# A change to a kernel

A Trainium2 kernel in Tile. Each change is traced through the code before it is run; then its result is given, and at the end why.

## The inputs

From the reference program:

~~~python
D_MODEL = 1024
BATCH = 1
SEQ = 256
DEPTH = 1
CHUNK = 64
N_MEM = 256
A_HEADS = 8
A_HEAD_DIM = 64
A_WIDTH = A_HEADS * A_HEAD_DIM
DECAY_LORA = 64
AAA_LORA = 64
GATE_LORA = 128
LNX_EPS = 64e-5
B_BLOCKS = 8
B_WIDTH = 512
B_BLOCK_DIM = B_WIDTH // B_BLOCKS
B_CONV = 4
LRU_C = 8.0
X_HEADS = 4
X_HEAD_DIM = D_MODEL // X_HEADS
D_FF = 2816
FFN_CONV = 3
NORM_EPS = 1e-6
RWKV_COLS = 3 * A_WIDTH + DECAY_LORA + AAA_LORA + GATE_LORA
P_IN = RWKV_COLS + 2 * B_WIDTH + 2 * D_MODEL
DEPTH_2 = 2
Q_BLOCK = 128
EPS = 1e-6
NEG_INF = -1e30
ROPE_THETA = 500000.0
RET_THETA = 10000.0
RET_HEADS = 4
RET_DK = 64
RET_DV = 128
MLA_HEADS = 8
MLA_Q_RANK = 256
MLA_KV_RANK = 128
MLA_NOPE = 64
MLA_ROPE = 32
MLA_DV = 64
DIFF_HEADS = 4
DIFF_HD = 64
DIFF_ROT = DIFF_HD // 4
N_BRANCH = 3
BRANCH_WIDTH = 512
CROSS_HEADS = 4
CROSS_HD = D_MODEL // CROSS_HEADS
IN_WIDTH = sum(IN_SPLITS)
_drawn_inputs = setup_inputs
def setup_inputs(seed=0):
    out = dict(first_inputs(seed))
    for name, value in second_inputs(seed + 1).items():
        if name != "x":
            out[name + "_2"] = value
    return out
def setup_inputs(seed=0):
    import zlib
    import numpy as np
    out = dict(_drawn_inputs(seed))
    spreads = {}
    factors = {'k_k': 7.45,
     'lnx_b': 3.18,
     'b_rg_a': 8.0,
     'b_rg_x': 8.0,
     'norm_x_g': 5.622,
     'norm_mem_g': 3.348,
     'ffn_conv_b': 2.949,
     'mla_q_norm_2': 8.0,
     'mla_kv_norm_2': 4.313,
     'diff_lambda_2': 5.016}
    for name, (base, spread) in spreads.items():
        noise = np.random.default_rng([zlib.crc32(name.encode()), seed]).standard_normal(out[name].shape)
        drawn = base * np.exp(spread * noise) if base else spread * noise
        out[name] = __import__('jax').numpy.asarray(drawn.astype(out[name].dtype))
    for name, factor in factors.items():
        out[name] = (out[name] * factor).astype(out[name].dtype)
    return out
~~~

## The kernel

This version passes the check below. Parts that the changes do not touch are left out, as marked.

~~~python
import math
from contextlib import ExitStack
import concourse.bass as bass
import concourse.tile as tile
from concourse import mybir
from concourse._compat import with_exitstack
F32 = mybir.dt.float32
F32R = mybir.dt.float32r
I32 = mybir.dt.int32
AF = mybir.ActivationFunctionType
ALU = mybir.AluOpType
AX = mybir.AxisListType
PSUM = bass.MemoryType.PSUM
D = 1024
KD = 8
T = 256
# ... lines 17 to 22 stand in the diff
LNX_EPS = 64e-5
NEG = -1e30
VEC = [
    ("b_in", 38), ("mu_shift", 14), ("w0", 4), ("a0", 4), ("k_k", 4), ("k_a", 4), ("r_k", 4),
    ("lnx_g", 4), ("lnx_b", 4), ("conv_b_w", 16), ("conv_b_b", 4), ("b_rg_a", 4), ("b_rg_x", 4),
    ("lru_lambda", 4), ("ffn_conv_w", 66), ("ffn_conv_b", 22),
]
VOFF, _o = {}, 0
for _n, _c in VEC:
    VOFF[_n] = _o
    _o += _c
NVEC = _o
TWO_PI, _r = [], 2 * math.pi
for _i in range(3):
    _e = math.floor(math.log2(_r)) - 7
    _p = math.floor(_r / 2.0 ** _e) * 2.0 ** _e
    TWO_PI.append(_p)
    _r -= _p
TWO_PI.append(_r)
# ... lines 42 to 77 left out
class Core:
# ... lines 79 to 88 left out
    def bank(self, tag="p"):
        return self.ps.tile([128, 512], F32, tag=tag, name="b" + tag, bufs=2)
    def wide(self, i):
        return self.ps.tile([128, 1024], F32, tag="a%d" % i, name="a%d" % i, bufs=1)
    def s4(self, shape, dtype=F32, name="s4"):
        return self.sl4.tile(shape, dtype, tag="s4", name=name)
# ... lines 95 to 98 left out
    def pool(self, name, bufs=1, side=None):
        self.uid += 1
        kw = {} if side is None else {"side": side}
        return self.tc.tile_pool(name="%s%d" % (name, self.uid), bufs=bufs, reuse_waits="tile", **kw)
    def mkR(self, pool):
        def R(name, shape, dtype=F32, bufs=None):
            return pool.tile(shape, dtype, tag=name, name=name, bufs=bufs)
        return R
    def phase(self, pool):
        self.R = self.mkR(pool)
        return self.R
    def merge(self, tiles):
        out = []
        for jj, m in enumerate(tiles):
# ... lines 113 to 119 stand in the diff
        for n in names:
# ... lines 121 to 126 stand in the diff
            self.nc.sync.dma_start(out=t, in_=self.a["cst"][:, o:o + c])
            self.cst[n] = t
    def setup(self):
        nc = self.nc
        self.x0 = self.load_x(self.a["x"][0])
        self.load_const(["ident"])
# ... lines 133 to 135 left out
    def split(self, src, h, l):
        first = self.nc.scalar.copy(out=h, in_=src)
        self.nc.vector.tensor_tensor(out=l, in0=src, in1=h.bitcast(F32), op=ALU.subtract)
        return first.ins
    def weights(self, src, a, b, new=None):
        raw = self.wp.tile([128, a, b], F32, tag="raw", name="raw")
        self.nc.sync.dma_start(out=raw, in_=src)
        new = new or self.mkR(self.wp)
        w = Pair(new("wh", [128, a, b], F32R), new("wl", [128, a, b], F32R))
        self.split(raw, w.h, w.l)
        return w
    def wcols(self, src, c0, n, nk=KD):
        v = src.rearrange("(k p) n -> p k n", p=128)
        step = min(nk, 1024 // n)
        out = []
        for k in range(0, nk, step):
            s = min(step, nk - k)
            w = self.weights(v[:, k:k + s, c0:c0 + n], s, n)
            out += [w[:, i, :] for i in range(s)]
        return out
    def mm3(self, out, a, b, start, stop):
        mm = self.nc.tensor.matmul
        mm(out, a.h, b.h, start=start, stop=False, skip_group_check=True)
        mm(out, a.h, b.l, start=False, stop=False, skip_group_check=True)
        mm(out, a.l, b.h, start=False, stop=stop, skip_group_check=True)
    def mm(self, out, a, b, start=True, stop=True):
        self.nc.tensor.matmul(out, a, b, start=start, stop=stop, skip_group_check=True)
    def fm_pair(self, b, name, bufs):
        p = Pair(self.R(name + "h", [128, 2, T], F32R, bufs), self.R(name + "l", [128, 2, T], F32R, bufs))
        self.split(b.rearrange("p (a c) -> p a c", a=2), p.h, p.l)
        return [p[:, 0, :], p[:, 1, :]]
    def proj_fm(self, w, xt, c0=0, n=2, tag="p"):
        b = self.bank(tag)
# ... lines 169 to 184 left out
        for half in range(2):
# ... lines 186 to 213 left out
    def rstd(self, ss, scale, eps, n=1, post=None):
# ... lines 215 to 225 left out
    def rms(self, x, junk, post=1.0, g=None):
        nc = self.nc
        ss = self.small(2, "ss")
        ag = None if g is None else self.s4([128, D], F32, "ag")
# ... lines 230 to 242 left out
    def normed(self, x, g):
        xn = self.s4([128, D], F32, "xn")
        r, _ = self.rms(x, xn)
# ... lines 246 to 250 left out
    def norm_T(self, xs, gsrc, dst=None):
        nc = self.nc
        g = self.gvec(gsrc)
        xt = dst
        for t in range(2):
            xn = self.normed(xs[t], g)
            if xt is None:
                xt = [Pair(self.s4([128, 4, T], F32R, "xth"), self.s4([128, 4, T], F32R, "xtl")) for _ in range(2)]
            for half in range(2):
                b = self.bank("c")
                for j in range(4):
                    k = half * 4 + j
                    nc.tensor.transpose(b[:, j * 128:(j + 1) * 128], xn[:, k * 128:(k + 1) * 128], self.ident)
                d = xt[half][:, :, t * 128:(t + 1) * 128]
                self.last_copy = self.split(b.rearrange("p (k c) -> p k c", k=4), d.h, d.l)
        return [xt[k // 4][:, k % 4, :] for k in range(KD)]
    def residual(self, xs, acc, gsrc=None, scale=1.0):
        nc = self.nc
# ... lines 269 to 275 stand in the diff
                    nc.vector.tensor_tensor(out=x[:, s], in0=acc[t][:, s], in1=xs[t][:, s], op=ALU.add)
            else:
                r, ag = self.rms(acc[t], x, scale, g)
                for h in range(2):
                    s = slice(h * 512, h * 512 + 512)
                    nc.vector.scalar_tensor_tensor(out=x[:, s], in0=ag[:, s], scalar=r, in1=xs[t][:, s],
                                                   op0=ALU.mult, op1=ALU.add)
            out.append(x)
        return out
    def load_x(self, src):
        xs = []
        for t in range(2):
            x = self.s4([128, D], F32, "x")
            self.nc.sync.dma_start(out=x, in_=src[t * 128:(t + 1) * 128, :])
            xs.append(x)
        return xs
    def ffn(self, xs, gsrc, w_in, w_out, hidden, fill=None):
        xt = self.norm_T(xs, gsrc)
# ... lines 294 to 311 left out
    def swiglu_hidden(self, j, bg, bu):
        nc = self.nc
        sg = self.R("sg", [128, 512])
# ... lines 315 to 318 left out
    def vec(self, name, i):
        o = VOFF[name] + i
        return self.vecs[:, o:o + 1]
    def conv_hidden(self, j, bg, bu):
# ... lines 323 to 325 left out
        for i in range(2):
# ... lines 327 to 329 left out
            nc.scalar.activation(out=c[:, i, :], in_=g, func=AF.Identity, scale=w[2],
                                 bias=self.vec("ffn_conv_b", f))
# ... lines 332 to 339 left out
    def mem_T(self, mem, gsrc, R):
        dst = [Pair(R("mth%d" % i, [128, 4, T], F32R), R("mtl%d" % i, [128, 4, T], F32R)) for i in range(2)]
        return self.norm_T(self.load_x(mem), gsrc, dst)
# ... lines 343 to 352 left out
    def softmax_bank(self, v, n, scale, p):
# ... lines 354 to 356 left out
        nm = self.small(n, "nm")
# ... lines 358 to 365 left out
    def cross(self, xs, gx, w_q, w_o, mt, w_kv, raw=(), mid=None):
        nc = self.nc
        R = self.R
        xt = self.norm_T(xs, gx)
        after = self.last_copy
# ... lines 371 to 393 left out
        def values(h):
# ... lines 395 to 401 left out
            b = self.bank("c")
# ... lines 403 to 407 left out
        for i in range(len(raw), 8):
            get(i)
        for h in range(4 + LAG):
            if h < 4:
                for i in (h, 4 + h):
                    if i < len(raw):
# ... lines 414 to 416 left out
                values(h - LAG)
        if mid:
            mid()
        return self.down_all([outs[h][i] for h in range(4) for i in range(2)], w_o)
# ... lines 421 to 432 stand in the diff
        nc.vector.tensor_scalar(out=out[:, :, 0:1], in0=pb[:, :, 0:1], scalar1=-1.0, scalar2=None, op0=ALU.mult)
        for i in range(2):
            nc.vector.scalar_tensor_tensor(out=out[:, i, :], in0=out[:, i, :], scalar=self.vec("mu_shift", f0 + i),
# ... lines 436 to 450 stand in the diff
        kf, rf = F("kf"), F("rf")
        vf = self.R("i3_%d" % hf, [128, 2, 2, T])[:, 0]
# ... lines 453 to 462 stand in the diff
        I = lambda k: self.R("i%d_%d" % (k, hf), [128, 8, 128])
        I2 = lambda k: self.R("i%d_%d" % (k, hf), [128, 2, 2, T])
        W = lambda: self.wide(hf)
        v8 = lambda b: b.rearrange("p (u c) -> p u c", u=8)
        two = lambda b: b.rearrange("p (i c) -> p i c", i=2)
        flat = lambda t: t.rearrange("p i c -> p (i c)")
        js = [2 * hf, 2 * hf + 1]
        units = [(e, p, j) for e in range(2) for p in range(2) for j in range(2)]
# ... lines 471 to 490 stand in the diff
        for i, j in enumerate(js):
            V.tensor_scalar(out=kk[:, i, :], in0=kf[:, i, :], scalar1=vec("k_k", j), scalar2=None, op0=ALU.mult)
        V.tensor_tensor(out=t, in0=kk, in1=kk, op=ALU.mult)
        b = W()
        for i in range(2):
            mm(b[:, i * T:(i + 1) * T], cst["bd"], t[:, i, :])
        V.tensor_scalar(out=m, in0=two(b[:, 0:512]), scalar1=1e-24, scalar2=None, op0=ALU.max)
        S.activation(out=y, in_=m, func=AF.Ln)
        S.activation(out=y, in_=y, func=AF.Exp, scale=-0.5)
        V.tensor_tensor(out=t, in0=y, in1=y, op=ALU.mult)
        V.scalar_tensor_tensor(out=t, in0=t, scalar=-0.5, in1=m, op0=ALU.mult, op1=ALU.mult)
        V.scalar_tensor_tensor(out=y, in0=t, scalar=1.5, in1=y, op0=ALU.add, op1=ALU.mult)
        V.tensor_tensor(out=kk, in0=kk, in1=y, op=ALU.mult)
        ep, en = m, y
        for i in range(2):
            V.tensor_tensor_scan(out=cl[:, i, :], data0=cst["reset"], data1=lw[:, i, :], initial=0.0,
                                 op0=ALU.mult, op1=ALU.add)
        V.tensor_tensor(out=lw, in0=cl, in1=lw, op=ALU.subtract)
        S.activation(out=lw, in_=lw, func=AF.Exp)
        S.activation(out=ep, in_=cl, func=AF.Exp)
        S.activation(out=en, in_=cl, func=AF.Exp, scale=-1.0)
        ar = Rh("ar", [128, 2, 2, 2, 128])
        for p in range(2):
            V.scalar_tensor_tensor(out=ar[:, :, p, 0, :], in0=kk[:, :, tok(p)], scalar=-1.0, in1=lw[:, :, tok(p)],
                                   op0=ALU.mult, op1=ALU.mult)
# ... lines 516 to 526 stand in the diff
        for i, j in enumerate(js):
            V.scalar_tensor_tensor(out=bon[:, i, :], in0=rf[:, i, :], scalar=vec("r_k", j), in1=kf[:, i, :],
                                   op0=ALU.mult, op1=ALU.mult)
        V.tensor_tensor(out=kf, in0=kf, in1=en, op=ALU.mult)
        b = W()
        for i in range(2):
            mm(b[:, i * T:(i + 1) * T], cst["bd"], bon[:, i, :])
        V.tensor_tensor(out=bon, in0=two(b[:, 0:512]), in1=vf, op=ALU.mult)
        anv = Rh("anv", [128, 2, 4, 2, 64])
        tmb = Rh("tmb", [128, 2, 2, 128])
        tmk = Rh("tmk", [128, 2, 2, 128])
        tmv = Rh("tmv", [128, 2, 2, 128])
        for group in (((lambda p: ar[:, :, p, 0, :]), None), ((lambda p: bf[:, :, tok(p)]), tmb)), \
                (((lambda p: kf[:, :, tok(p)]), tmk), ((lambda p: vf[:, :, tok(p)]), tmv)):
            b = W()
            for q, (src, dst) in enumerate(group):
# ... lines 543 to 563 left out
        mt, n = I(0), I(4)
# ... lines 565 to 570 left out
        V.tensor_tensor(out=x, in0=v8(b), in1=lv8(0), op=ALU.mult)
        V.tensor_tensor(out=x, in0=x, in1=idb, op=ALU.add)
# ... lines 573 to 577 left out
        S.copy(out=anv[:, :, :, 1, :].rearrange("p e q c -> p (e q) c"),
               in_=b[:, 0:512].rearrange("p (u c) -> p u c", u=8))
        for lv in range(2, 7):
# ... lines 581 to 596 left out
            else:
                for u in range(8):
                    mm(b[:, uc(u)], y[:, u, :], xt_[:, u, :])
                V.tensor_tensor(out=xt_, in0=v8(b), in1=xt_, op=ALU.add)
        xx = self.R("i1_%d" % hf, [128, 2, 4, 2, 64])
        b = W()
        for u in range(8):
            mm(b[:, uc(u)], xt_[:, u, :], anv_u(u).rearrange("p a c -> p (a c)"))
        for k in range(2):
            S.copy(out=xx[:, k].rearrange("p q e c -> p e q c"),
                   in_=b.rearrange("p (e q a c) -> p e q a c", e=2, q=4, a=2)[:, :, :, k, :])
        rb, rk = I(0), I(4)
        inner(bf, 1, rb)
        inner(kf, 1, rk)
        qp = self.R("i3_%d" % hf, [128, 4, 2, 128])
        b = W()
        for u, (e, p, j) in enumerate(units):
            q = p * 2 + j
            mm(b[rows(e), uc(q)], xx[:, 0, q, e, :], rb[:, u, :])
        V.tensor_tensor(out=qp[:, 0:2], in0=b[:, 0:512].rearrange("p (a j c) -> p a j c", a=2, j=2),
                        in1=ar[:, :, :, 1, :].rearrange("p j a c -> p a j c"), op=ALU.add)
        bdb = cst["bd"].unsqueeze(1).to_broadcast([128, 2, 128])
        idb2 = self.ident.unsqueeze(1).to_broadcast([128, 2, 128])
        pair = lambda r, k, p, j: xx[r, k, p * 2 + j, :, :].rearrange("p e c -> p (e c)")
        st = self.R("anv%d" % hf, [128, 3, 2, 128])
        b = W()
        for q, (p, r) in enumerate(((0, rows(1)), (1, rows(0)))):
            for j in range(2):
                mm(b[:, q * 512 + j * 128:q * 512 + j * 128 + 128], pair(r, 0, p, j), tmb[r, p, j, :])
# ... lines 626 to 656 stand in the diff
        yc = self.R("i2_%d" % hf, [128, 2, 8, 64])
        yc, ys = yc[:, 0], yc[:, 1]
        V.tensor_tensor(out=yc, in0=bv, in1=mu.unsqueeze(2).to_broadcast([128, 8, 64]), op=ALU.subtract)
        S.activation(out=ys, in_=yc, func=AF.Square)
        va = self.small(8, "gva")
        V.tensor_reduce(out=va, in_=ys, axis=AX.X, op=ALU.add)
        rs = self.rstd(va, 1.0 / 64, LNX_EPS, 8)
        V.tensor_tensor(out=yc, in0=yc, in1=rs.unsqueeze(2).to_broadcast([128, 8, 64]), op=ALU.mult)
        b = W()
        for q in range(4):
            nc.tensor.transpose(b[:, uc(q)], yc[:, 2 * q:2 * q + 2, :].rearrange("p h c -> p (h c)"), self.ident)
        z = self.R("i0_%d" % hf, [128, 2, T])
        for i, j in enumerate(js):
            S.activation(out=z[:, i, :].rearrange("p (a c) -> p a c", a=2),
                         in_=b[:, 0:512].rearrange("p (a j c) -> p a j c", a=2, j=2)[:, :, i, :],
                         func=AF.Identity, scale=vec("lnx_g", j), bias=vec("lnx_b", j))
        V.tensor_tensor(out=z, in0=z, in1=bon, op=ALU.add)
        V.tensor_tensor(out=z, in0=z, in1=gf, op=ALU.mult)
# ... lines 675 to 681 stand in the diff
                for i in range(2):
                    self.biased(dst[:, j + i, :], b, i, f0 + j + i, func)
        return px, gy, Pair(self.s4([128, 4, T], F32R, "lhh"), self.s4([128, 4, T], F32R, "lhl"))
    def rglru_consts(self):
        nc, a = self.nc, self.a
        V, S = nc.vector, nc.scalar
        wg = self.s4([128, 2, 4, 128], F32, "wrg")
        nc.gpsimd.memset(wg, 0.0)
        wg = [wg[:, 0], wg[:, 1]]
        for nm, g in zip(("w_rg_a", "w_rg_x"), wg):
            for e in range(2):
                nc.sync.dma_start(out=g[e * 64:(e + 1) * 64, :, e * 64:(e + 1) * 64],
                                  in_=a[nm][0, e::2].rearrange("j i o -> i j o"))
        o = VOFF["lru_lambda"]
        lam = self.vecs[:, o:o + 4]
        e, s, s2, q, ls = [self.keep(4, "ls%d" % i) for i in range(5)]
        V.scalar_tensor_tensor(out=e, in0=lam, scalar=-1.0, in1=lam, op0=ALU.mult, op1=ALU.min)
        S.activation(out=e, in_=e, func=AF.Exp)
        V.tensor_scalar(out=s, in0=e, scalar1=2.0, scalar2=None, op0=ALU.add)
        V.reciprocal(out=s, in_=s)
        V.tensor_tensor(out=s, in0=s, in1=e, op=ALU.mult)
        V.tensor_tensor(out=s2, in0=s, in1=s, op=ALU.mult)
        V.tensor_scalar(out=q, in0=s2, scalar1=2.0 / 17, scalar2=2.0 / 15, op0=ALU.mult, op1=ALU.add)
        for n in (13, 11, 9, 7, 5, 3, 1):
            V.tensor_tensor(out=q, in0=q, in1=s2, op=ALU.mult)
            V.tensor_scalar(out=q, in0=q, scalar1=2.0 / n, scalar2=None, op0=ALU.add)
        V.tensor_tensor(out=q, in0=q, in1=s, op=ALU.mult)
# ... lines 709 to 716 stand in the diff
        V, S = nc.vector, nc.scalar
# ... lines 718 to 740 stand in the diff
            S.activation(out=th, in_=th, func=AF.Exp, scale=-0.5)
            V.tensor_tensor(out=ga, in0=th, in1=th, op=ALU.mult)
# ... lines 743 to 757 stand in the diff
        Rg = self.phase(gate_pool)
        with self.pool("m1") as pool:
            self.phase(pool)
            lora = self.lora(xt)
            krv = [self.rwkv_proj(xt, 0)]
# ... lines 763 to 789 stand in the diff
        return self.residual(self.load_x(a["x"][0]), acc)
    def kv_job(self, mt, w_kv, raw):
        todo = list(enumerate(raw))
        def fill(n):
            for _ in range(min(n, len(todo))):
                i, r = todo.pop(0)
                b = self.kv_chunk(mt, w_kv, i)
                self.nc.scalar.copy(out=r.rearrange("p i c -> p (i c)"), in_=b)
        return fill
    def run(self, out):
        a, nc = self.a, self.nc
        n2 = a["cross_norms_2"]
        side = ExitStack()
        mem = {}
# ... lines 804 to 810 stand in the diff
            mem.update(mt=mt, raw=raw, fill=self.kv_job(mt, a["cross_wkv_2"][l], raw))
        fill = lambda n: mem["fill"](n)
        def start_ffn():
            fill(2)
# ... lines 815 to 825 stand in the diff
        xs = self.final_norm(self.residual(xs, acc), a["norm_final_g"])
        with self.pool("b2") as pool:
            self.load_const(["ret"], pool)
            for l in range(2):
                acc = self.ffn(xs, a["ffn1_norms_2"][l, 0], a["ffn1_w13_2"][l], a["ffn1_w2_2"][l], self.swiglu_hidden,
                               lambda: fill(3))
                xs = self.residual(xs, acc, a["ffn1_norms_2"][l, 1], 0.5)
                acc = self.mix2(l, xs, lambda: fill(6))
                xs = self.residual(xs, acc, a["mix_norms_2"][l, 1])
                with self.pool("cr") as cp:
                    self.phase(cp)
                    acc = self.cross(xs, n2[l, 0], a["cross_wq_2"][l], a["cross_wo_2"][l], mem["mt"],
                                     a["cross_wkv_2"][l], mem["raw"], mid=(lambda: prepare(1)) if l == 0 else None)
                xs = self.residual(xs, acc, n2[l, 1])
                acc = self.ffn(xs, a["ffn2_norms_2"][l, 0], a["ffn2_w13_2"][l], a["ffn2_w2_2"][l], self.swiglu_hidden,
                               (lambda: fill(2)) if l == 0 else None)
                xs = self.residual(xs, acc, a["ffn2_norms_2"][l, 1], 0.5)
        for t in range(2):
            nc.sync.dma_start(out=out[t * 128:(t + 1) * 128, :], in_=xs[t])
        side.close()
    def rope_tables(self):
        nc = self.nc
        V, S = nc.vector, nc.scalar
# ... lines 849 to 852 left out
        V.tensor_copy(out=pf, in_=pos)
# ... lines 854 to 875 left out
        V.tensor_scalar(out=ns, in0=out[1], scalar1=-1.0, scalar2=None, op0=ALU.mult)
        self.cos, self.sin, self.nsin = out[0], out[1], ns
    def rope(self, out, x, n, hw, t, o):
        V = self.nc.vector
# ... lines 880 to 884 left out
        one = [128, n, hw]
        V.tensor_tensor(out=tb[:, :, 0, :], in0=xv[:, :, 1, :], in1=tab(self.nsin).unsqueeze(1).to_broadcast(one), op=ALU.mult)
        V.tensor_tensor(out=tb[:, :, 1, :], in0=xv[:, :, 0, :], in1=tab(self.sin).unsqueeze(1).to_broadcast(one), op=ALU.mult)
        V.tensor_tensor(out=ov, in0=xv, in1=tab(self.cos).unsqueeze(1).unsqueeze(1).to_broadcast(sh), op=ALU.mult)
        V.tensor_tensor(out=ov, in0=ov, in1=tb, op=ALU.add)
# ... lines 890 to 903 left out
    def head_norm(self, b, post):
        nc = self.nc
        o = self.R("pd", [128, 8, 128], bufs=2)
        v = b.rearrange("p (h c) -> p h c", h=8)
        nc.scalar.activation(out=o, in_=v, func=AF.Square)
        ss = self.small(8, "hn")
        nc.vector.tensor_reduce(out=ss, in_=o, axis=AX.X, op=ALU.add)
        r = self.rstd(ss, 1.0 / 128, EPS, 8, post)
        nc.vector.tensor_tensor(out=o, in0=v, in1=r.unsqueeze(2).to_broadcast([128, 8, 128]), op=ALU.mult)
        return o
# ... lines 914 to 918 left out
    def mla_low(self, l, xt):
        nc, a, R = self.nc, self.a, self.R
        V, S = nc.vector, nc.scalar
# ... lines 922 to 924 left out
        bs = self.proj_tm(self.wcols(a["w_in_2"][l], 1536, 416), xt, 416)
        mt = Pair(self.s4([128, 3, T], F32R, "mlh"), self.s4([128, 3, T], F32R, "mll"))
        kr = R("kr", [128, 2, 32])
        for t in range(2):
# ... lines 929 to 938 left out
            b2 = self.bank("c")
# ... lines 940 to 943 left out
    def mla_half(self, l, low, hf):
        a, R = self.a, self.R
        V, S = self.nc.vector, self.nc.scalar
# ... lines 947 to 949 left out
        for q, (nm, w, lo, hi) in enumerate((("mla_wq_b_2", 384, 0, 2), ("mla_wkv_b_2", 512, 2, 3))):
            bs = self.proj_tm(self.wcols(a[nm][l], hf * w, w, hi - lo), m[lo:hi], w)
# ... lines 952 to 967 left out
        V, S, R = self.nc.vector, self.nc.scalar, self.R
# ... lines 969 to 990 left out
    def diff_lam(self, l):
        nc, R = self.nc, self.R
        V, S = nc.vector, nc.scalar
        lp = R("dlp", [128, 4, 64])
        nc.sync.dma_start(out=lp.rearrange("p a c -> p (a c)"),
                          in_=self.a["diff_lambda_2"][l].rearrange("a c -> (a c)").partition_broadcast(128))
        V.tensor_tensor(out=lp[:, 0:2, :], in0=lp[:, 0::2, :], in1=lp[:, 1::2, :], op=ALU.mult)
        le = self.small(2, "le")
        V.tensor_reduce(out=le, in_=lp[:, 0:2, :], axis=AX.X, op=ALU.add)
        S.activation(out=le, in_=le, func=AF.Exp)
        nlam = R("nlam", [128, 1])
        V.tensor_tensor(out=nlam, in0=le[:, 1:2], in1=le[:, 0:1], op=ALU.subtract)
        V.tensor_scalar(out=nlam, in0=nlam, scalar1=-self.lam_init(l), scalar2=None, op0=ALU.add)
# ... lines 1004 to 1007 left out
        S = self.nc.scalar
# ... lines 1009 to 1022 left out
    def tokens(self, src, c0, xt):
        vt = self.s4([128, 2, 512], F32, "vt")
        bs = self.proj_tm(self.wcols(src, c0, 512), xt, 512)
# ... lines 1026 to 1028 left out
    def diff_att(self, l, ft, vt, nlam, bp):
        V, S, R = self.nc.vector, self.nc.scalar, self.R
        pts = {}
        first = None
        for t, w, heads in ((0, 128, [0, 1, 2, 3]), (1, 256, [0, 1]), (1, 256, [2, 3])):
# ... lines 1034 to 1040 left out
            p, rc = self.masked_softmax(v, R("pd", [128, 8, 128], bufs=2).rearrange("p a c -> p (a c)").rearrange(
# ... lines 1042 to 1044 left out
            V.tensor_tensor(out=p[:, 0:n, :], in0=p[:, 0:n, :], in1=p[:, n:, :], op=ALU.add)
# ... lines 1046 to 1048 left out
            b = self.wide(0)
            pt = R("pt", [128, 2, 384], bufs=3)
            for i, h in enumerate(heads):
                self.transposes(b[:, i * 512:i * 512 + 384], [first[:, h, :], p[:, i, 0:128], p[:, i, 128:256]])
                pts[h] = pt[:, i, :]
            S.copy(out=pt, in_=b.rearrange("p (i c) -> p i c", i=2)[:, :, 0:384])
        b = self.wide(0)
        self.pv_tokens(b, pts, vt)
        self.to_branch(bp, self.head_norm(b, 1.0 - self.lam_init(l)), 0)
    def ret_gate(self, l, xt):
        nc = self.nc
# ... lines 1060 to 1067 stand in the diff
        pts = {}
        dec = self.cst["ret"].rearrange("p (h c) -> p h c", h=4)
        for q in range(2):
            b = self.wide(1)
            for e in range(2):
                r = slice(e * 64, e * 64 + 64)
                qf, kf = ft[r, q, :], ft[r, 2 + q, :]
                self.mm(b[:, e * 512:e * 512 + T], kf[:, 0:128], qf)
                self.mm(b[:, e * 512 + T:e * 512 + 384], kf[:, 128:T], qf[:, 128:T])
            pt = R("pt", [128, 2, 384], bufs=3)
            V.tensor_tensor(out=pt, in0=b.rearrange("p (e c) -> p e c", e=2)[:, :, 0:384],
                            in1=dec[:, 2 * q:2 * q + 2, :], op=ALU.mult)
            for e in range(2):
# ... lines 1081 to 1087 stand in the diff
        nc, a = self.nc, self.a
        xt = self.norm_T(xs, a["mix_norms_2"][l, 0])
        fill()
        w_in = a["w_in_2"][l]
        with self.pool("m2") as pool:
# ... lines 1093 to 1097 left out
            for q in range(2):
                bs = self.proj_tm(self.wcols(w_in, 1952 + q * 512, 512), xt, 512)
                self.rotated(bs, dft[:, q * 4:q * 4 + 4, :], 8, 8, 48, 0)
# ... lines 1101 to 1104 left out
            rft = self.s4([128, 4, T], F32, "rft")
            self.rotated(self.proj_tm(self.wcols(w_in, 0, 512), xt, 512), rft, 8, 32, 0, 1)
            heads = self.mla_half(l, low, 1)
            self.mla_att(heads, bps[1][:, 2:4, :])
            rv = self.tokens(w_in, 512, xt)
            sg = self.ret_gate(l, xt)
            order = (2, 1, 0)
            gates = {}
# ... lines 1113 to 1125 stand in the diff
            for jj in range(4):
                gate(order[0], jj)
            for jj in range(4):
                branch(order[0], jj)
            with self.tc.high_priority(offset=self.tc.cur_priority - start):
                self.ret_att(rft, rv, sg, bps[0])
            for n in order[1:]:
                for jj in range(4):
                    gate(n, jj)
                    branch(n, jj)
            merged = self.merge([gates[order[0], jj] for jj in range(4)])
# ... lines 1137 to 1142 left out
_INS = [
    'x', 'mem', 'norm_mix_g', 'w_in', 'w_lora_up', 'a_lora_up', 'g_lora_up', 'w_branch_a', 'w_rg_a', 'w_rg_x',
# ... lines 1145 to 1149 left out
def kernel(**inputs):
# ... lines 1151 to 1157 left out
    vecs = [_np.asarray(inputs[n])[0].reshape(c, 128).T for n, c in VEC]
# ... lines 1159 to 1171 left out
~~~

## The check

Each version is built for the chip and then run in the instruction-level simulator with its race detector on. The run must end, and the outputs must be finite and agree with the reference within bounds. A version can fail by a data race, a semaphore race, a deadlock, NaN or inf, wrong values, a read of memory that it has not written, or a refusal by the build. The simulator fills memory that was never written with NaN and refuses most reads of bytes that still belong to an earlier tile. Tile gives a tile its slot at its first write; tiles of one tag take their slots in the order in which the code first writes them, while other ready work may be reordered; a deadlock over slots is found when the kernel is built.

## Change 1, to the kernel above

~~~diff
--- before.py
+++ after.py
@@ -17,6 +17,7 @@
 FF = 2816
 NJ = FF // 256
 LAG = 1
+NEARLY = 2
 TAIL = 3
 FTAIL = 3
 EPS = 1e-6
@@ -113,7 +114,9 @@
             if jj % 2 == 0:
                 p = Pair(self.s4([128, 4, T], F32R, "mh"), self.s4([128, 4, T], F32R, "ml"))
             o = p[:, (jj % 2) * 2:(jj % 2) * 2 + 2, :]
-            self.split(m, o.h, o.l)
+            self.nc.scalar.activation(out=o.h, in_=m, func=AF.Copy, scale=0.5)
+            self.nc.vector.scalar_tensor_tensor(out=o.l, in0=m, scalar=0.5, in1=o.h.bitcast(F32), op0=ALU.mult,
+                                                op1=ALU.subtract)
             out += [o[:, 0, :], o[:, 1, :]]
         return out
     def load_const(self, names, pool=None):
@@ -121,6 +124,8 @@
             if n == "vecs":
                 self.vecs = pool.tile([128, NVEC], F32, name="vecs")
                 self.nc.sync.dma_start(out=self.vecs, in_=self.a["vecs"])
+                self.hvecs = pool.tile([128, NVEC], F32, name="hvecs")
+                self.nc.vector.tensor_scalar(out=self.hvecs, in0=self.vecs, scalar1=0.5, scalar2=None, op0=ALU.mult)
                 continue
             o, c = COFF[n]
             t = (pool or self.const).tile([128, c], F32, name="c_" + n, tag="c_" + n)
@@ -269,7 +274,7 @@
         g = self.gvec(gsrc) if gsrc is not None else None
         out = []
         for t in range(2):
-            x = self.s4([128, D], F32, "x")
+            x = xs[t] if g is None else self.s4([128, D], F32, "x")
             if g is None:
                 for h in range(2):
                     s = slice(h * 512, h * 512 + 512)
@@ -421,12 +426,17 @@
     def final_norm(self, xs, gsrc):
         g = self.gvec(gsrc)
         return [self.normed(x, g) for x in xs]
+    def half(self, name, i):
+        o = VOFF[name] + i
+        return self.hvecs[:, o:o + 1]
     def biased(self, out, b, i, f, func=AF.Identity):
-        self.nc.scalar.activation(out=out, in_=b[:, i * T:(i + 1) * T], func=func, bias=self.vec("b_in", f))
+        h = func == AF.Tanh
+        self.nc.scalar.activation(out=out, in_=b[:, i * T:(i + 1) * T], func=func, scale=0.5 if h else 1.0,
+                                  bias=self.half("b_in", f) if h else self.vec("b_in", f))
     def shifted(self, xt, f0, out):
         nc = self.nc
         b = self.proj_fm(self.wcols(self.a["w_in"][0], f0 * 128, 256), xt)
-        pb = self.R("pb", [128, 2, T], bufs=2)
+        pb = self.R("pb", [128, 2, T], bufs=5)
         for i in range(2):
             self.biased(pb[:, i, :], b, i, f0 + i)
         nc.vector.tensor_tensor(out=out[:, :, 1:], in0=pb[:, :, :T - 1], in1=pb[:, :, 1:], op=ALU.subtract)
@@ -436,15 +446,16 @@
                                            in1=pb[:, i, :], op0=ALU.mult, op1=ALU.add)
     def lora(self, xt):
         nc, a, R = self.nc, self.a, self.R
-        lw_up = R("lwup", [128, 512])
+        lu = R("lu", [128, 2, 512])
+        lw_up, g_up = lu[:, 0], lu[:, 1]
         nc.sync.dma_start(out=lw_up[0:64], in_=a["w_lora_up"][0])
         nc.sync.dma_start(out=lw_up[64:128], in_=a["a_lora_up"][0])
-        g_up = R("gup", [128, 512])
         nc.sync.dma_start(out=g_up, in_=a["g_lora_up"][0])
         lp = R("lp", [128, 2, T])
         self.shifted(xt, 12, lp)
         nc.scalar.activation(out=lp[0:64, 0, :], in_=lp[0:64, 0, :], func=AF.Tanh)
-        nc.scalar.activation(out=lp[:, 1, :], in_=lp[:, 1, :], func=AF.Sigmoid)
+        nc.scalar.activation(out=lp[:, 1, :], in_=lp[:, 1, :], func=AF.Tanh, scale=0.5)
+        nc.vector.tensor_scalar(out=lp[:, 1, :], in0=lp[:, 1, :], scalar1=0.5, scalar2=0.5, op0=ALU.mult, op1=ALU.add)
         return lw_up, g_up, lp
     def rwkv_proj(self, xt, hf):
         F = lambda n: self.R("%s%d" % (n, hf), [128, 2, T])
@@ -453,10 +464,29 @@
         for dst, f0 in ((kf, 4), (rf, 0), (vf, 8)):
             self.shifted(xt, f0 + 2 * hf, dst)
         return kf, rf, vf
-    def rwkv(self, lora, krv, hf, zp):
+    def lora_up(self, lora, hf):
+        S, vec, mm = self.nc.scalar, self.vec, self.mm
+        lw_up, g_up, lp = lora
+        js = [2 * hf, 2 * hf + 1]
+        uc = lambda u: slice(u * 128, (u + 1) * 128)
+        W = lambda: self.wide(hf)
+        lwag = self.R("i0_%d" % hf, [128, 2, 2, T])
+        lw, ag, gf = lwag[:, 0], lwag[:, 1], self.R("gf%d" % hf, [128, 2, T])
+        b = W()
+        for q, (dst, r0, nm) in enumerate(((lw, 0, "w0"), (ag, 64, "a0"))):
+            for i, j in enumerate(js):
+                mm(b[:, q * 512 + i * T:q * 512 + (i + 1) * T], lw_up[r0:r0 + 64, uc(j)], lp[r0:r0 + 64, 0, :])
+            for i, j in enumerate(js):
+                S.activation(out=dst[:, i, :], in_=b[:, q * 512 + i * T:q * 512 + (i + 1) * T], func=AF.Tanh,
+                             scale=0.5, bias=self.half(nm, j))
+        b = W()
+        for i, j in enumerate(js):
+            mm(b[:, i * T:(i + 1) * T], g_up[:, uc(j)], lp[:, 1, :])
+        S.copy(out=gf.rearrange("p i c -> p (i c)"), in_=b[:, 0:512])
+        return lw, ag, gf
+    def rwkv(self, lup, krv, hf, zp):
         nc, cst, vec, mm = self.nc, self.cst, self.vec, self.mm
         V, G, S = nc.vector, nc.gpsimd, nc.scalar
-        lw_up, g_up, lp = lora
         kf, rf, vf = krv
         Rh = lambda n, shape: self.R("%s%d" % (n, hf), shape)
         F = lambda n: Rh(n, [128, 2, T])
@@ -471,20 +501,8 @@
         uc = lambda u: slice(u * 128, (u + 1) * 128)
         rows = lambda e: slice(e * 64, e * 64 + 64)
         tok = lambda p: slice(p * 128, p * 128 + 128)
-        lwag = I2(0)
-        lw, ag, gf = lwag[:, 0], lwag[:, 1], F("gf")
-        b = W()
-        for q, (dst, r0, nm) in enumerate(((lw, 0, "w0"), (ag, 64, "a0"))):
-            for i, j in enumerate(js):
-                mm(b[:, q * 512 + i * T:q * 512 + (i + 1) * T], lw_up[r0:r0 + 64, uc(j)], lp[r0:r0 + 64, 0, :])
-            for i, j in enumerate(js):
-                S.activation(out=dst[:, i, :], in_=b[:, q * 512 + i * T:q * 512 + (i + 1) * T], func=AF.Sigmoid,
-                             bias=vec(nm, j))
-        b = W()
-        for i, j in enumerate(js):
-            mm(b[:, i * T:(i + 1) * T], g_up[:, uc(j)], lp[:, 1, :])
-        S.copy(out=flat(gf), in_=b[:, 0:512])
-        V.tensor_scalar(out=lw, in0=lw, scalar1=-0.6065306597126334, scalar2=None, op0=ALU.mult)
+        lw, ag, gf = lup
+        V.tensor_scalar(out=lw, in0=lw, scalar1=1.0, scalar2=-0.5 * 0.6065306597126334, op0=ALU.add, op1=ALU.mult)
         kk = F("kk")
         t01, t2c = I2(1), I2(2)
         t, m, y, cl = t01[:, 0], t01[:, 1], t2c[:, 0], t2c[:, 1]
@@ -516,11 +534,11 @@
             V.tensor_tensor(out=ar[:, :, p, 1, :], in0=rf[:, :, tok(p)], in1=ep[:, :, tok(p)], op=ALU.mult)
         wend = self.keep(8, "wend%d" % hf)
         V.tensor_copy(out=wend.rearrange("p (j c) -> p j c", j=2), in_=ep[:, :, 63::64])
-        V.tensor_tensor(out=kk, in0=kk, in1=ag, op=ALU.mult)
-        V.tensor_tensor(out=kk, in0=kk, in1=en, op=ALU.mult)
+        V.scalar_tensor_tensor(out=kk, in0=ag, scalar=1.0, in1=kk, op0=ALU.add, op1=ALU.mult)
+        V.scalar_tensor_tensor(out=kk, in0=kk, scalar=0.5, in1=en, op0=ALU.mult, op1=ALU.mult)
         bf = kk
         for i, j in enumerate(js):
-            V.tensor_scalar(out=ag[:, i, :], in0=ag[:, i, :], scalar1=-1.0, scalar2=vec("k_a", j),
+            V.tensor_scalar(out=ag[:, i, :], in0=ag[:, i, :], scalar1=-1.0, scalar2=self.half("k_a", j),
                             op0=ALU.add, op1=ALU.mult)
         V.scalar_tensor_tensor(out=kf, in0=ag, scalar=1.0, in1=kf, op0=ALU.add, op1=ALU.mult)
         bon = rf
@@ -626,31 +644,32 @@
         for q in range(2):
             V.tensor_tensor(out=qp[:, 2 + q], in0=two(b[:, q * 512:q * 512 + 256]), in1=bdb, op=ALU.mult)
             V.tensor_tensor(out=qp[:, 2 + q], in0=qp[:, 2 + q], in1=idb2, op=ALU.add)
+        b, b2 = W(), self.bank("c")
+        sts = [b[:, 0:256], b[:, 256:512], b2[:, 0:256]]
+        bo = b[:, 512:1024]
+        o = lambda c, j: sts[c][:, j * 128:(j + 1) * 128]
         for c in range(3):
             p, r = c // 2, rows(c % 2)
-            b = W()
-            o = lambda j: b[:, j * 128:(j + 1) * 128]
             for j in range(2):
-                mm(o(j), tmb[r, p, j, :], pair(r, 1, p, j), j == 0, False)
-                mm(o(j), tmk[r, p, j, :], tmv[r, p, j, :], False, c == 0 and j == 1)
+                mm(o(c, j), tmb[r, p, j, :], pair(r, 1, p, j), c != 1 and j == 0, False)
+                mm(o(c, j), tmk[r, p, j, :], tmv[r, p, j, :], False, c == 0)
+        for u, (e, p, j) in enumerate(units):
+            h = p * 4 + 2 * j + e
+            oh = bo[:, h * 64:(h + 1) * 64]
+            mm(oh, rb[:, u, :], xx[:, 1, p * 2 + j, e, :], u == 0, False)
+            mm(oh, rk[:, u, :], tmv[:, p, j, rows(e)], False, False)
+        for c in range(3):
             if c:
                 for j in range(2):
-                    mm(o(j), qp[:, 1 + c, j, :], st[:, c - 1, j, :], False, j == 1)
+                    mm(o(c, j), qp[:, 1 + c, j, :], st[:, c - 1, j, :], False, True)
             for j in range(2):
-                V.scalar_tensor_tensor(out=st[:, c, j, :], in0=o(j), scalar=wend[:, j * 4 + c:j * 4 + c + 1],
+                V.scalar_tensor_tensor(out=st[:, c, j, :], in0=o(c, j), scalar=wend[:, j * 4 + c:j * 4 + c + 1],
                                        in1=cst["bd"], op0=ALU.mult, op1=ALU.mult)
-        b = W()
-        for u, (e, p, j) in enumerate(units):
-            h = p * 4 + 2 * j + e
-            o = b[:, h * 64:(h + 1) * 64]
-            mm(o, rb[:, u, :], xx[:, 1, p * 2 + j, e, :], u == 0, False)
-            mm(o, rk[:, u, :], tmv[:, p, j, rows(e)], False, False)
-        for c in range(1, 4):
-            p, r = c // 2, rows(c % 2)
+            p, r = (c + 1) // 2, rows((c + 1) % 2)
             for j in range(2):
-                o = (p * 2 + j) * 128
-                mm(b[r, o:o + 128], qp[:, p, j, r], st[:, c - 1, j, :], False, c == 3 and j == 1)
-        bv = b[:, 0:512].rearrange("p (h c) -> p h c", h=8)
+                q = (p * 2 + j) * 128
+                mm(bo[r, q:q + 128], qp[:, p, j, r], st[:, c, j, :], False, c == 2 and j == 1)
+        bv = bo.rearrange("p (h c) -> p h c", h=8)
         mu = self.small(8, "gmu")
         V.tensor_reduce(out=mu, in_=bv, axis=AX.X, op=ALU.add)
         V.tensor_scalar(out=mu, in0=mu, scalar1=1.0 / 64, scalar2=None, op0=ALU.mult)
@@ -675,7 +694,7 @@
         self.split(z, zp.h, zp.l)
     def rglru_proj(self, xt):
         px = self.s4([128, 4, T], F32, "px")
-        gy = self.R("gy", [128, 4, T])
+        gy = self.R("lu", [128, 4, T])
         for dst, f0, func in ((px, 14, AF.Identity), (gy, 18, AF.Gelu_apprx_tanh)):
             for j in (0, 2):
                 b = self.proj_fm(self.wcols(self.a["w_in"][0], (f0 + j) * 128, 256), xt)
@@ -709,8 +728,8 @@
         V.tensor_scalar(out=ls, in0=lam, scalar1=0.0, scalar2=None, op0=ALU.min)
         V.tensor_tensor(out=ls, in0=ls, in1=q, op=ALU.subtract)
         ls8 = self.keep(8, "ls8")
-        V.tensor_scalar(out=ls8[:, 0:4], in0=ls, scalar1=8.0, scalar2=None, op0=ALU.mult)
-        V.tensor_scalar(out=ls8[:, 4:8], in0=ls, scalar1=16.0, scalar2=None, op0=ALU.mult)
+        V.tensor_scalar(out=ls8[:, 0:4], in0=ls, scalar1=4.0, scalar2=None, op0=ALU.mult)
+        V.tensor_scalar(out=ls8[:, 4:8], in0=ls, scalar1=8.0, scalar2=None, op0=ALU.mult)
         return wg, ls8
     def rglru(self, consts, proj):
         nc, vec, mm = self.nc, self.vec, self.mm
@@ -718,23 +737,28 @@
         wg, ls8 = consts
         pxs, gy, hp = proj
         out = []
-        F = lambda n: self.R("l" + n, [128, T])
-        for j in range(4):
-            xb, ga, gx, ex, e2 = F("xb"), F("ga"), F("gx"), F("ex"), F("e2")
-            px = pxs[:, j, :]
-            cw = [vec("conv_b_w", q_ * 4 + j) for q_ in range(4)]
-            S.activation(out=xb, in_=px, func=AF.Identity, scale=cw[3], bias=vec("conv_b_b", j))
-            for d in (1, 2, 3):
-                V.scalar_tensor_tensor(out=xb[:, d:], in0=px[:, :T - d], scalar=cw[3 - d],
-                                       in1=xb[:, d:], op0=ALU.mult, op1=ALU.add)
-            b = self.bank("c")
-            for q, (w, dst, nm) in enumerate(((wg[0], ga, "b_rg_a"), (wg[1], gx, "b_rg_x"))):
-                mm(b[:, q * T:(q + 1) * T], w[:, j, :], xb)
-                S.activation(out=dst, in_=b[:, q * T:(q + 1) * T], func=AF.Sigmoid, bias=vec(nm, j))
+        z1, z2 = [lambda j, o=o: ls8[:, o + j:o + j + 1] for o in (0, 4)]
+        for j0 in (0, 2):
+            xb, ga, gx, ex, e2 = [self.R("pb", [128, 2, T], bufs=5) for _ in range(5)]
+            px = pxs[:, j0:j0 + 2, :]
+            ba, bx = self.bank("c"), self.bank("c")
+            for i in range(2):
+                j = j0 + i
+                cw = [vec("conv_b_w", q_ * 4 + j) for q_ in range(4)]
+                S.activation(out=xb[:, i, :], in_=px[:, i, :], func=AF.Identity, scale=cw[3], bias=vec("conv_b_b", j))
+                for d in (1, 2, 3):
+                    V.scalar_tensor_tensor(out=xb[:, i, d:], in0=px[:, i, :T - d], scalar=cw[3 - d],
+                                           in1=xb[:, i, d:], op0=ALU.mult, op1=ALU.add)
+            for w, bk, dst, nm in ((wg[0], ba, ga, "b_rg_a"), (wg[1], bx, gx, "b_rg_x")):
+                for i in range(2):
+                    mm(bk[:, i * T:(i + 1) * T], w[:, j0 + i, :], xb[:, i, :], i == 0, i == 1)
+                for i in range(2):
+                    S.activation(out=dst[:, i, :], in_=bk[:, i * T:(i + 1) * T], func=AF.Tanh, scale=0.5,
+                                 bias=self.half(nm, j0 + i))
             th = px
-            S.activation(out=ex, in_=ga, func=AF.Exp, scale=ls8[:, j:j + 1])
-            S.activation(out=e2, in_=ga, func=AF.Exp, scale=ls8[:, 4 + j:5 + j])
-            S.activation(out=th, in_=ga, func=AF.Tanh, scale=ls8[:, j:j + 1])
+            for dst, f, z in ((ex, AF.Exp, z1), (e2, AF.Exp, z2), (th, AF.Tanh, z1)):
+                for i in range(2):
+                    S.activation(out=dst[:, i, :], in_=ga[:, i, :], func=f, scale=z(j0 + i), bias=z(j0 + i))
             V.scalar_tensor_tensor(out=e2, in0=e2, scalar=1.0, in1=th, op0=ALU.add, op1=ALU.mult)
             V.tensor_scalar(out=e2, in0=e2, scalar1=-1.0, scalar2=1e-30, op0=ALU.mult, op1=ALU.max)
             S.activation(out=th, in_=e2, func=AF.Ln)
@@ -743,15 +767,18 @@
             V.scalar_tensor_tensor(out=ga, in0=ga, scalar=-0.5, in1=e2, op0=ALU.mult, op1=ALU.mult)
             V.scalar_tensor_tensor(out=th, in0=ga, scalar=1.5, in1=th, op0=ALU.add, op1=ALU.mult)
             V.tensor_tensor(out=e2, in0=e2, in1=th, op=ALU.mult)
-            V.memset(e2[:, 0:1], 1.0)
-            V.tensor_tensor(out=xb, in0=xb, in1=gx, op=ALU.mult)
-            V.tensor_tensor(out=xb, in0=xb, in1=e2, op=ALU.mult)
-            V.tensor_tensor_scan(out=ga, data0=ex, data1=xb, initial=0.0, op0=ALU.mult, op1=ALU.add)
-            V.tensor_tensor(out=ga, in0=ga, in1=gy[:, j, :], op=ALU.mult)
-            self.split(ga, hp.h[:, j, :], hp.l[:, j, :])
-            out.append(hp[:, j, :])
+            V.memset(e2[:, :, 0:1], 1.0)
+            V.scalar_tensor_tensor(out=xb, in0=gx, scalar=1.0, in1=xb, op0=ALU.add, op1=ALU.mult)
+            V.scalar_tensor_tensor(out=xb, in0=xb, scalar=0.5, in1=e2, op0=ALU.mult, op1=ALU.mult)
+            for i in range(2):
+                V.tensor_tensor_scan(out=ga[:, i, :], data0=ex[:, i, :], data1=xb[:, i, :], initial=0.0,
+                                     op0=ALU.mult, op1=ALU.add)
+            V.tensor_tensor(out=ga, in0=ga, in1=gy[:, j0:j0 + 2, :], op=ALU.mult)
+            h = hp[:, j0:j0 + 2, :]
+            self.split(ga, h.h, h.l)
+            out += [h[:, 0, :], h[:, 1, :]]
         return out
-    def mix1(self, gate_pool, load, side):
+    def mix1(self, gate_pool, load, early, side):
         nc, a = self.nc, self.a
         xt = self.norm_T(self.x0, a["norm_mix_g"][0])
         load(["vecs"])
@@ -763,27 +790,30 @@
             load(["bd", "up", "lvl", "reset"])
             consts = self.rglru_consts()
             krv.append(self.rwkv_proj(xt, 1))
+            lup = [self.lora_up(lora, hf) for hf in range(2)]
             proj = self.rglru_proj(xt)
             zp = Pair(self.s4([128, 4, T], F32R, "zh"), self.s4([128, 4, T], F32R, "zl"))
             start = self.tc.cur_priority
             yb = self.rglru(consts, proj)
-            with self.tc.high_priority(offset=self.tc.cur_priority - start):
-                for hf in range(2):
-                    self.rwkv(lora, krv[hf], hf, zp[:, 2 * hf:2 * hf + 2, :])
-            ya = [zp[:, j, :] for j in range(4)]
             gates = []
             for jj in (4, 5, 6, 7, 0, 1, 2, 3):
                 b = self.proj_fm(self.wcols(a["w_in"][0], 2816 + jj * 256, 256), xt)
                 g = Rg("gate", [128, 2, T], bufs=8)
                 for i in range(2):
-                    self.biased(g[:, i, :], b, i, 22 + 2 * jj + i, AF.Sigmoid)
+                    self.biased(g[:, i, :], b, i, 22 + 2 * jj + i, AF.Tanh)
                 gates.append(g)
+            early()
+            with self.tc.high_priority(offset=self.tc.cur_priority - start):
+                for hf in range(2):
+                    self.rwkv(lup[hf], krv[hf], hf, zp[:, 2 * hf:2 * hf + 2, :])
+            ya = [zp[:, j, :] for j in range(4)]
         side()
         for y, nm, g0 in ((yb, "w_branch_b", 0), (ya, "w_branch_a", 4)):
             for jj in range(4):
                 b = self.proj_fm(self.wcols(a[nm][0], jj * 256, 256, 4), y)
                 g = gates[g0 + jj]
-                nc.vector.tensor_tensor(out=g, in0=b.rearrange("p (i c) -> p i c", i=2), in1=g, op=ALU.mult)
+                nc.vector.scalar_tensor_tensor(out=g, in0=g, scalar=1.0, in1=b.rearrange("p (i c) -> p i c", i=2),
+                                               op0=ALU.add, op1=ALU.mult)
                 if g0:
                     nc.vector.tensor_tensor(out=g, in0=g, in1=gates[jj], op=ALU.add)
         acc = self.down_all(self.merge(gates[4:8]), a["w_mix_out"][0])
@@ -804,7 +834,10 @@
         def open_side():
             self.rawp = side.enter_context(self.pool("raw", side="right"))
             mem["R"] = self.mkR(side.enter_context(self.pool("mt", side="right")))
-            mem["mt"] = self.mem_T(a["mem"][0], a["norm_mem_g"][0], mem["R"])
+        def early(pool):
+            mem["mt"] = self.norm_T(self.load_x(a["mem"][0]), a["norm_mem_g"][0])
+            mem["raw"] = [pool.tile([128, 2, T], F32, name="raw_b1%d" % i) for i in range(NEARLY)]
+            self.kv_job(mem["mt"], a["w_ckv"][0], mem["raw"])(8)
         def prepare(l):
             mt = self.mem_T(a["mem_2"][0], n2[l, 2], mem["R"])
             raw = [self.rawp.tile([128, 2, T], F32, tag="raw%d" % i, name="raw%d" % i) for i in range(6)]
@@ -815,11 +848,11 @@
             self.rope_tables()
         with self.pool("b1") as pool:
             with self.pool("gt") as gp:
-                xs = self.mix1(gp, lambda names: self.load_const(names, pool), open_side)
+                xs = self.mix1(gp, lambda names: self.load_const(names, pool), lambda: early(pool), open_side)
             with self.pool("cr") as cp:
                 self.phase(cp)
                 acc = self.cross(xs, a["norm_x_g"][0], a["w_cq"][0], a["w_co"][0], mem["mt"], a["w_ckv"][0],
-                                 mid=lambda: prepare(0))
+                                 mem["raw"], mid=lambda: prepare(0))
             xs = self.residual(xs, acc)
             acc = self.ffn(xs, a["norm_ffn_g"][0], a["w_ffn_in"][0], a["w_ffn_out"][0], self.conv_hidden,
                            start_ffn)
@@ -1060,8 +1093,9 @@
         sg = self.s4([128, 2, 512], F32, "sg")
         bs = self.proj_tm(self.wcols(self.a["w_in_2"][l], 1024, 512), xt, 512)
         for t in range(2):
-            nc.scalar.activation(out=sg[:, t, :], in_=bs[t], func=AF.Sigmoid)
-            nc.vector.tensor_tensor(out=sg[:, t, :], in0=bs[t], in1=sg[:, t, :], op=ALU.mult)
+            nc.scalar.activation(out=sg[:, t, :], in_=bs[t], func=AF.Tanh, scale=0.5)
+            nc.vector.scalar_tensor_tensor(out=sg[:, t, :], in0=sg[:, t, :], scalar=1.0, in1=bs[t],
+                                           op0=ALU.add, op1=ALU.mult)
         return sg
     def ret_att(self, ft, vt, sg, bp):
         V, R = self.nc.vector, self.R
@@ -1081,7 +1115,7 @@
                 pts[2 * q + e] = pt[:, e, :]
         b = self.wide(1)
         self.pv_tokens(b, pts, vt)
-        o = self.head_norm(b, None)
+        o = self.head_norm(b, 0.5)
         V.tensor_tensor(out=o, in0=o, in1=sg.rearrange("p t (h c) -> p (t h) c", h=4), op=ALU.mult)
         self.to_branch(bp, o, 1)
     def mix2(self, l, xs, fill):
@@ -1113,13 +1147,14 @@
             def gate(n, jj):
                 b = self.proj_fm(self.wcols(w_in, 3488 + n * D + jj * 256, 256), xt)
                 g = R("gm" if n == order[0] else "gate", [128, 2, T], bufs=4 if n == order[0] else 2)
-                nc.scalar.activation(out=g.rearrange("p i c -> p (i c)"), in_=b, func=AF.Sigmoid)
+                nc.scalar.activation(out=g.rearrange("p i c -> p (i c)"), in_=b, func=AF.Tanh, scale=0.5)
                 gates[n, jj] = g
             def branch(n, jj):
                 y = [bps[n][:, k, :] for k in range(4)]
                 b = self.proj_fm(self.wcols(a["w_branch_2"][l, n], jj * 256, 256, 4), y)
                 g, m = gates[n, jj], gates[order[0], jj]
-                nc.vector.tensor_tensor(out=g, in0=b.rearrange("p (i c) -> p i c", i=2), in1=g, op=ALU.mult)
+                nc.vector.scalar_tensor_tensor(out=g, in0=g, scalar=1.0, in1=b.rearrange("p (i c) -> p i c", i=2),
+                                               op0=ALU.add, op1=ALU.mult)
                 if n != order[0]:
                     nc.vector.tensor_tensor(out=m, in0=m, in1=g, op=ALU.add)
             start = self.tc.cur_priority
~~~

### Trace

1. Hunks in order.
- `NEARLY = 2`.
- `merge`: split now scales by 0.5.
- `load_const`: new tile `hvecs` = 0.5·`vecs` in pool b1.
- `residual`: writes in place into `xs[t]` when `g is None`.
- `half`, `biased`: Tanh form with halved scale and bias; tag `pb` goes from bufs 2 to 5.
- `lora`: `lwup` and `gup` become one tile `lu` [128,2,512]; the sigmoid goes through Tanh.
- `lora_up`: moved out of `rwkv`; tags `i0_hf`, `gf`, wide bank `a{hf}`.
- `rwkv`: constants rescaled; state loop uses one wide tile `b`, bank `c` tile `b2`, `bo = b[:, 512:1024]`, new start flags.
- `rglru_proj`: `gy` takes tag `lu`.
- `ls8` factors 4 and 8; `rglru` handles two j per trip on tag `pb` and both `c` banks.
- `mix1`: gates and `early()` traced before `rwkv`.
- `early`: `mem["mt"]` moves from pool `mt` to tag `s4`; two `raw_b1` tiles.
- `ret_gate`, `head_norm(b, 0.5)`, and the `mix2` gate and branch in Tanh form.

2. Do the Tanh forms equal the sigmoids? σ(x) = (tanh(x/2)+1)/2.
- `biased`: tanh(0.5·x + 0.5·b). The test `func == AF.Tanh` is false for Gelu_apprx_tanh and Identity, so those keep `vec`.
- `lw`: (t+1)·(−0.5·0.6065) = −0.6065σ.
- `kk`: (t+1)·kk, then ·0.5·en.
- `ag`: (t−1)·0.5·k_a = (σ−1)·k_a.
- `ex`: exp(z·t+z) with z = 4·ls gives exp(8·ls·σ); `e2` with z = 8·ls gives exp(16·ls·σ); `th` uses z1.
- `xb`: (gx+1)·xb·0.5·e2.
- Branches give 2σ·b; both `merge` callers (mix1, mix2) have doubled gates and `merge` halves exactly.
- `sg` = 2σ·x, and `post=0.5` compensates; `diff_att` passes `post` as a multiplier too, but the body of `rstd` is left out.
Near saturation t+1 loses relative accuracy, with absolute error around 1e-7 plus table error. The algebra matches on every printed line.

3. Is `hvecs` written before use? `load(["vecs"])` comes second in `mix1`, ahead of `lora` and every `half` call. All `half` users sit in `mix1`, inside pool b1. Closed.

4. PSUM start flags in the state loop. The Trainium skill, PSUM — Partial Sum Buffer, states that a first matmul clears the written-bits of the whole 2 KiB bank on the quadrants it writes; later matmuls overwrite where the bit is clear and add where it is set.
- c=0, bank 0 of `b`: j=0 has `c != 1 and j == 0` true and clears the bank over 128 partitions; columns 0:128 are overwritten, then tmk adds. j=1 has start False, columns 128:256 clear, overwrite then add.
- c=1: columns 256:512 of the same bank, never started; bits are clear from c=0, so overwrite then add.
- c=2: `b2[:, 0:256]`, j=0 starts its own bank.
- `bo` is bank 1: `u == 0` clears it, M = 128; h = 0..7 are disjoint 64-column groups.
- Late loop: `mm(o(c, j), qp[:, 1 + c, ...], st[:, c - 1, ...], False, True)` adds onto set bits; no start touches bank 0 in between. Stop has no effect on the bits.
Output index: c=0 gives p=0, rows(1), st[0]; c=1 gives p=1, rows(0), st[1]; c=2 gives p=1, rows(1), st[2]. The old loop had c=1,2,3 with st[c−1], the same triples. The sums are unchanged.

5. Row tiles sharing bank 0? c=0 uses `rows(0)`, c=1 uses `rows(1)`: K = 64 operands at partitions 0 and 64, different row tiles. Formerly each c took a fresh `b = W()` with vector reads between. Now `mm(o(0,1), tmk[0:64], ...)` is followed directly on TensorE by `mm(o(1,0), tmb[64:128], ...)`, both writing bank 0 of one tile, all 128 partitions, columns 128:256 and 256:384. The same skill page states that two TensorE writes from different row tiles of one tiling mode into one bank and quadrant collide, and that disjoint columns do not help between engines. Tile gives two TensorE instructions queue order only. The passing code avoids the pattern at each printed place: `q * 512` for `rows(1)`/`rows(0)`, for `r0` 0/64, and `e * 512` in `ret_att`. Matmuls of different row groups run concurrently by the Trainium skill, TensorE: Matmul & The Clock Gate; in-order start and end does not remove the overlap. All inputs (`tmb`, `tmk`, `tmv`, `xx`) are ready earlier, so no wait falls between the two. c=2 goes to `b2`, a different bank from c=1. Finding: an unordered same-bank pair at the c=0 to c=1 boundary, on every schedule.

6. Tag `lu`, one slot. `lu` is 2·512·4 = 4096 B, `gy` is 4·256·4 = 4096 B. The last readers of `lu` are the `lora_up` matmuls, traced before `rglru_proj`. They need `W()` (free) and first writes of `i0_hf` and `gf`, which have no earlier tile. `gy` waits for the release, and nothing in `lora_up` depends on `gy`. No cycle.

7. Tag `pb`, five slots. Seven `shifted` tiles are each released after their own reads. `rglru` trip j0=0 holds xb, ga, gx, ex, e2: exactly 5. Trip j0=2 writes xb, ga, gx, ex, e2 in that order, each waiting on trip-0 tiles whose readers need nothing from trip 2. `th = px` is overwritten only after the conv reads of both i. Closed.

8. Bank `c`, two slots. `ba` and `bx` take both; each is released after its Tanh reads; start at i=0 clears the bank, i=1 overwrites columns 256:512, K = 128. The order of first writes is rglru, then `norm_T` inside `early`, then `b2` of hf 0 and hf 1. So `b2` waits on `early`'s transposes, which need `s4` slots for x, g, xn, xth, xtl.

9. `s4` pressure. Live at `early`: xt (4), wg, px, hp (2), zp (2, first written later), plus x (2), g, xn and 4 mt tiles; mt stays live into `cross`. wg and px free after `rglru`. The slot count of `sl4` is left out, so the peak cannot be compared. The in-place residual removes two tiles later. A slot deadlock or a space refusal at build is possible but not shown by printed lines; SBUF changes by +6 KiB for `pb`, −5 KiB for the `l*` tags, −4 KiB for `gy`, +4 KiB for raw, under 1 KiB for `hvecs`.

10. In-place residual: out and in1 cover the same slice element for element, in0 is PSUM. `xs` is read by `norm_T` earlier, tracked by Tile. Nothing reads the old value afterwards.

11. `raw` with two tiles: `min(8, 2)` chunks 0 and 1 are written by `scalar.copy`; `cross` fetches 2..7 and takes `i < len(raw)` from raw. Distinct names give distinct tags. Written before read.

12. Weighing. The arithmetic and the start flags hold. A build-time deadlock over `s4` or `c` would come first but rests on an unseen count. The collision of step 5 follows from printed lines: `sts[0]` and `sts[1]` lie in one bank and are written back to back from row tiles 0 and 64 with no wait. The forecast is a PSUM bank conflict reported as a data race in the first `rwkv` state loop.

Verdict before the run: it fails with a data race (chance of passing: 27 in 100).

### Result

The version failed with a data race.

~~~text
PsumBankConflict: PSUM bank conflict (core 0): PE WRITE(a0_2080) and the earlier PE WRITE(a0_2080) both use PSUM bank 4, partitions 0-31, and nothing orders them: the earlier instruction is PE instruction #1137 and engine PE is only synchronized with PE instructions through #1126. PSUM collision: two Tensor Engine matmuls from different row tiles (stationary operands at SBUF partitions 0 and 64, tiling mode 64x128) write the same PSUM bank quadrant (partitions 0-127 and 0-127) without ordering. The PE array runs different row tiles of one tiling mode concurrently; on trn2 this is NRT error 1004 (PSUM_COLLISION) at 4 or more fp32 columns per matmul and silently wrong sums at 1-2 columns.
Prior Instruction I-2085 :  PE Matmult out=[dt.float32@a0_2080_set+128:[[1024, 128], [1, 128]]] in=[dt.float32@tmv0_1800_set+128:[[512, 64], [1, 128]], dt.float32@tmk0_1799_set+128:[[512, 64], [1, 128]]] start_tensor_calc=False stop_tensor_calc=True tile_size=(64, 128) tile_position=(0, 0) 
Current Instruction I-2086 :  PE Matmult out=[dt.float32@a0_2080_set+256:[[1024, 128], [1, 128]]] in=[dt.float32@i1_0_2025_set+66048:[[1024, 64], [1, 128]], dt.float32@tmb0_1798_set+32768:[[512, 64], [1, 128]]] start_tensor_calc=False stop_tensor_calc=False tile_size=(64, 128) tile_position=(64, 0) 
~~~

## Trying a fix

Step 5 found it: #1137 is `tmb` at partition 64, `tile_position=(64, 0)`, c=1; the earlier write is `tmk` at partition 0, c=0. Both write `a0_2080`, bank 4. Each shared bank needs one row tile: pair c=0 with c=2, give c=1 `b2`.

~~~diff
--- before.py
+++ after.py
@@ -646,5 +646,5 @@
             V.tensor_tensor(out=qp[:, 2 + q], in0=qp[:, 2 + q], in1=idb2, op=ALU.add)
         b, b2 = W(), self.bank("c")
-        sts = [b[:, 0:256], b[:, 256:512], b2[:, 0:256]]
+        sts = [b[:, 0:256], b2[:, 0:256], b[:, 256:512]]
         bo = b[:, 512:1024]
         o = lambda c, j: sts[c][:, j * 128:(j + 1) * 128]
@@ -652,5 +652,5 @@
             p, r = c // 2, rows(c % 2)
             for j in range(2):
-                mm(o(c, j), tmb[r, p, j, :], pair(r, 1, p, j), c != 1 and j == 0, False)
+                mm(o(c, j), tmb[r, p, j, :], pair(r, 1, p, j), c != 2 and j == 0, False)
                 mm(o(c, j), tmk[r, p, j, :], tmv[r, p, j, :], False, c == 0)
         for u, (e, p, j) in enumerate(units):
~~~

Both 64-row users of the first bank now sit at partition 0, and the partition-64 pair has `b2` alone. Starts at c=0 and c=1 clear each bank once; c=2 finds clear bits and overwrites. No tile, slot or byte is added. The later matmuls span 128 rows, as before. The remaining risk is a fault hidden behind the collision, chiefly wrong values from the Tanh forms near saturation. Chance of passing: 80 in 100.

The patched version passed the check.

The run confirms the repair within the check's bounds; the patched version was not run on a chip. The first cause sentence misassigns a number: "#1137 is `tmb` at partition 64" is false. In the message the earlier instruction is #1137, so it is the `tmk` write of c=0. The pairing holds. The patch cures the fault: it gives the two row tiles different banks instead of a wait between them, and gives up no part of the change.

## Why change 1 failed

The deciding rule is that of the Trainium skill, PSUM — Partial Sum Buffer: program order does not separate TensorE writes from different row tiles of one tiling mode into one bank and quadrant.

Before the change, each c took a fresh `b = W()` with `bufs=1`, so its first matmul waited for the vector reads of the previous tile.

By the skill page a chip would be harmed too, with error 1004 at 4 or more fp32 columns, and these matmuls write 128 (not run).

The trace in hindsight. Step 5 decided it and named the exact pair of column ranges.

Step 10 is false in one clause: "`xs` is read by `norm_T` earlier" holds for two of the three calls without `gsrc`. In `mix1` the tiles come fresh from `load_x`.

Steps 2 (`rstd`), 8 and 9 (`sl4` slot count) rested on left-out lines. The failing version already built and ran, which settles the doubts of steps 8 and 9 about a slot deadlock or space refusal at build. The patched version keeps the Tanh forms and the in-place residual, and its outputs agree within the bounds. That bears out the results of steps 2 and 10 for the checked inputs, though no run tested either of them alone.

To carry over. When a change packs several matmul outputs into one PSUM tile or removes a per-trip tile allocation, list the bank, the output's quadrants and the operands' start partition for each matmul that takes only some of the array's rows. Writes from different row tiles of one tiling mode into one bank and quadrant need a wait or an explicit drain between them; without one, they need different banks or quadrants.
